# A change to a kernel

A Trainium2 kernel in raw Bass. Each change is traced through the code before it is run; then its result is given, and at the end why.

## The inputs

From the reference program:

~~~python
D_MODEL = 1024
BATCH = 1
SEQ = 256
DEPTH = 2
HEAD_DIM = 64
N_HEADS_DIFF = 4
N_HEADS_DIL = 6
N_HEADS_MOBA = 6
N_HEADS_MIX = N_HEADS_DIFF + N_HEADS_DIL + N_HEADS_MOBA
MIX_WIDTH = N_HEADS_MIX * HEAD_DIM
DIFF_HALF = HEAD_DIM // 2
ROPE_THETA = 500000.0
ROPE_FRACTION = 4
DILATED_PAIRS = ((128, 1), (512, 4), (2048, 16))
MOBA_BLOCK = 256
MOBA_TOPK = 3
MOBA_Q_CHUNK = 64
Q_BLOCK = 128
MEM_LEN = 256
N_HEADS_MEM = 4
MEM_WIDTH = N_HEADS_MEM * HEAD_DIM
D_FF = -(-(8 * D_MODEL) // (3 * 256)) * 256
EPS = 1e-6
kernel_name = "hymba_style_diff_dilated_moba_hybrid"
_drawn_inputs = setup_inputs
def setup_inputs(seed: int = 0) -> dict:
    key = jax.random.key(seed)
    ks = iter(jax.random.split(key, 40))
    def nrm(shape, scale):
        return jax.random.normal(next(ks), shape, dtype=jnp.float32) * scale
    def gain(shape):
        return 1.0 + nrm(shape, 0.02)
    L = DEPTH
    return {
        "x": nrm((BATCH, SEQ, D_MODEL), 1.0),
        "mem": nrm((BATCH, MEM_LEN, D_MODEL), 1.0),
        "positions": jnp.broadcast_to(jnp.arange(SEQ, dtype=jnp.int32)[None, :], (BATCH, SEQ)),
        "norm_mix": gain((L, D_MODEL)),
        "w_in": nrm((L, D_MODEL, 3 * MIX_WIDTH), D_MODEL ** -0.5),
        "qn_diff": gain((L, DIFF_HALF)),
        "kn_diff": gain((L, DIFF_HALF)),
        "lambda_q1": nrm((L, DIFF_HALF), 0.1),
        "lambda_k1": nrm((L, DIFF_HALF), 0.1),
        "lambda_q2": nrm((L, DIFF_HALF), 0.1),
        "lambda_k2": nrm((L, DIFF_HALF), 0.1),
        "subln_diff": gain((L, HEAD_DIM)),
        "qn_dil": gain((L, HEAD_DIM)),
        "kn_dil": gain((L, HEAD_DIM)),
        "qn_moba": gain((L, HEAD_DIM)),
        "kn_moba": gain((L, HEAD_DIM)),
        "w_out": nrm((L, MIX_WIDTH, D_MODEL), MIX_WIDTH ** -0.5),
        "norm_cross": gain((L, D_MODEL)),
        "norm_mem": gain((L, D_MODEL)),
        "w_mq": nrm((L, D_MODEL, MEM_WIDTH), D_MODEL ** -0.5),
        "w_mkv": nrm((L, D_MODEL, 2 * MEM_WIDTH), D_MODEL ** -0.5),
        "qn_mem": gain((L, HEAD_DIM)),
        "kn_mem": gain((L, HEAD_DIM)),
        "w_mo": nrm((L, MEM_WIDTH, D_MODEL), MEM_WIDTH ** -0.5),
        "norm_ffn": gain((L, D_MODEL)),
        "w_gate_up": nrm((L, D_MODEL, 2 * D_FF), D_MODEL ** -0.5),
        "w_down": nrm((L, D_FF, D_MODEL), D_FF ** -0.5),
    }
def setup_inputs(seed=0):
    import zlib
    import numpy as np
    out = dict(_drawn_inputs(seed))
    spreads = {}
    factors = {'norm_mix': 2.747,
     'qn_diff': 6.413,
     'kn_diff': 6.077,
     'lambda_q1': 8.0,
     'subln_diff': 4.376,
     'qn_dil': 8.0,
     'kn_dil': 8.0,
     'qn_moba': 8.0,
     'kn_moba': 8.0,
     'norm_cross': 8.0,
     'norm_mem': 8.0,
     'qn_mem': 8.0,
     'kn_mem': 8.0,
     'norm_ffn': 2.97}
    for name, (base, spread) in spreads.items():
        noise = np.random.default_rng([zlib.crc32(name.encode()), seed]).standard_normal(out[name].shape)
        drawn = base * np.exp(spread * noise) if base else spread * noise
        out[name] = __import__('jax').numpy.asarray(drawn.astype(out[name].dtype))
    for name, factor in factors.items():
        out[name] = (out[name] * factor).astype(out[name].dtype)
    return out
~~~

## The kernel

This version passes the check below. Parts that the changes do not touch are left out, as marked.

~~~python
import math
from contextlib import ExitStack
import numpy as np
import concourse.bass as bass
from concourse import mybir
P = 128
F32 = mybir.dt.float32
F32R = mybir.dt.float32r
I32 = mybir.dt.int32
ALU = mybir.AluOpType
ACT = mybir.ActivationFunctionType
AX_X = mybir.AxisListType.X
D = 1024
SEQ = 256
DEPTH = 2
HD = 64
HEADS = 16
DIFF, DIL, MOBA = 4, 6, 6
# ... lines 19 to 23 left out
T = SEQ // P
KC = D // P
HALF = KC // 2
NCHUNK = 3 * D // 512
FCH = FF // P
# ... lines 29 to 35 stand in the diff
X_MIX, X_CROSS, X_FFN = range(3)
X_BUILDS = 3
G_MIX, G_MEM, G_CROSS, G_FFN = range(4)
SOFTMAXES = [(h, (h % 2) * HD + a * 32, 32) for h in range(DIFF) for a in range(2)]
SOFTMAXES += [(h, (h % 2) * HD, HD) for h in range(DIFF, HEADS)]
NS = len(SOFTMAXES)
DUOS = NS // 2
HEADS_OF = [(d,) if d < DIFF else (2 * d - DIFF, 2 * d - DIFF + 1) for d in range(DUOS)]
NEG = -1.0e30
ROT = (((2 * DIFF, 32, 4, 0, 0), (4, 64, 8, 4 * HD, 8)),
# ... lines 46 to 49 left out
        self.sem, self.per_layer = sem, per_layer
    def at(self, layer, k):
        return layer * self.per_layer + k
def trunk(nc, x, mem, positions, w, gains, consts, out):
    with ExitStack() as ctx:
        def sb(name, shape, dt=F32):
            return ctx.enter_context(nc.sbuf_tensor(name, shape, dt))
        def signal(name, per_layer=1):
            return Signal(ctx.enter_context(nc.semaphore(name)), per_layer)
        raw = [sb(f"raw{s}", [P, 2048]) for s in range(RING)]
        whi = [sb(f"whi{s}", [P, 2048], F32R) for s in range(RING)]
        wlo = [sb(f"wlo{s}", [P, 2048], F32R) for s in range(RING)]
        xs = sb("xs", [P, T, D])
        mem_sb = sb("mem_sb", [P, T, D])
        both = sb("both", [P, 2, KC, SEQ], F32R)
# ... lines 65 to 70 left out
        hhi = nc.alloc_sbuf_tensor_at("hhi", [P, KC, SEQ], F32R, offset=qT_at)
        hlo = nc.alloc_sbuf_tensor_at("hlo", [P, KC, SEQ], F32R, offset=qT_at + 4 * KC * SEQ)
# ... lines 73 to 93 left out
        heads = qkv[:, :, 0:D]
# ... lines 95 to 128 left out
        mx = sb("mx", [P, NS, T])
        nm = sb("nm", [P, NS, T])
        zs = sb("zs", [P, NS, T])
        rz = sb("rz", [P, HEADS, T])
# ... lines 133 to 135 left out
        ps = ctx.enter_context(nc.psum_tensor("ps", [P, 8, 512], F32))
# ... lines 137 to 161 left out
        raw_in = [signal(f"raw_in{s}") for s in range(RING)]
        hi_done = [signal(f"hi_done{s}", FILLS) for s in range(RING)]
        lo_done = [signal(f"lo_done{s}", FILLS) for s in range(RING)]
        used = [signal(f"used{s}", FILLS) for s in range(RING)]
        t0_done = signal("first_tile_summed", 3)
        x_new = signal("x_new", 3 * T * 2)
        ss_done = signal("ss_done", 3)
        rs_ready = signal("rs_ready", 2)
        t_ps = signal("t_ps", 4 * X_BUILDS)
# ... lines 171 to 177 stand in the diff
        tile_done = signal("tile_done", NCHUNK + 1)
# ... lines 179 to 185 stand in the diff
        sqr = signal("sqr", 4)
        reduced = signal("reduced", 4)
        scaled = signal("scaled", 4)
        roped = signal("roped", 2)
        roped_dve = signal("roped_dve", 2)
        qkT_ps = signal("qkT_ps", 8)
        qkT_act = signal("qkT_act", 4)
        qkT_dve = signal("qkT_dve", 4)
        scores = signal("scores", DUOS)
        nmax = signal("nmax", NS)
        probs = signal("probs", NS)
        combined = signal("combined", DIFF)
# ... lines 198 to 204 stand in the diff
        m_pT_act, m_pT_dve = signal("m_pT_act", 1), signal("m_pT_dve", 3)
        m_pT_ps, m_pv = (signal(n, 4) for n in ("m_pT_ps", "m_pv"))
        om_ready, omT_ps, om_hi, om_lo = (signal(n, T) for n in ("om_ready", "omT_ps", "om_hi", "om_lo"))
        diag_ready, row_ps, row_out = (signal(n, 1) for n in ("diag_ready", "row_ps", "row_out"))
# ... lines 209 to 222 left out
        def rotary(part, rot, scratch):
            groups, width, half, col, at = rot
            y = qkv[:, :, part * D + col:part * D + col + groups * width]
            v = y.rearrange("p t (g w) -> p t g w", w=width)[:, :, :, 0:2 * half]
            size = T * groups * 2 * half
            m = [scratch[:, i, 0:size].rearrange("p (t g f) -> p t g f", t=T, f=2 * half) for i in range(2)]
            cos, sin = (tab[:, part, i, :, at:at + 2 * half].unsqueeze(2).to_broadcast((P, T, groups, 2 * half))
                        for i in range(2))
            lo, hi = slice(0, half), slice(half, 2 * half)
            return v, cos, sin, m, lo, hi
        def heads_of_half(part, half):
            return qkv[:, :, part * D + 512 * half:part * D + 512 * half + 512]
        def dmas_before_ffn(s, upto=U_FFN):
            return sum(1 for u in range(upto) if u % RING == s)
        per_layer_dmas = [dmas_before_ffn(s) + PAIRS * (2 if s < 2 else 1) for s in range(RING)]
        def raw_level(layer, u, pair=0):
            s = u % RING
# ... lines 240 to 244 left out
        def fill(u, pair=0):
            return u // RING + pair
        def used_before(layer, u, pair=0):
            return used[u % RING].at(layer, fill(u, pair))
        def used_after(layer, u, pair=0):
            return used[u % RING].at(layer, fill(u, pair) + 1)
        def row_gains(layer, u):
            if u < U_MKV:
                norm, first, n, width = G_MIX, 4 * (u % 2), 4, 512
            elif u < U_OUT:
                norm, first, n, width = G_MEM, 4 * (u - U_MKV), 4, 512
            elif U_MQ <= u < U_MO:
                norm, first, n, width = G_CROSS, 4 * (u - U_MQ), 4, MEM_W
            elif U_FFN <= u < U_FFN + 2:
# ... lines 259 to 270 left out
        def _(sp):
# ... lines 272 to 274 left out
            def load(layer, u, src, pair=0):
                s = u % RING
                if layer or u >= RING:
                    sp.wait_ge(hi_done[s].sem, hi_done[s].at(layer, fill(u, pair)))
                    sp.wait_ge(lo_done[s].sem, lo_done[s].at(layer, fill(u, pair)))
                for dst, part in src:
                    sp.dma_start(dst, part).then_inc(raw_in[s].sem, 16)
            def view(u, k):
                return raw[u % RING][:].rearrange("p (k n) -> p k n", k=k)
            for layer in range(DEPTH):
# ... lines 285 to 291 left out
                for i, c in enumerate(COLUMNS):
# ... lines 293 to 324 left out
        def _(pool):
# ... lines 326 to 372 left out
            for layer in range(DEPTH):
# ... lines 374 to 386 left out
                def rope_q(half):
                    pool.wait_ge(scaled.sem, scaled.at(layer, 2 * half + 1))
# ... lines 389 to 412 left out
        def _(act):
            act.dma_start(g_rows[:].rearrange("p l g k -> p (l g k)"), consts["g_rows"]).then_inc(s_rows.sem, 16)
            act.dma_start(freqs[:], consts["freqs"]).then_inc(s_freq.sem, 16)
            def split_hi(layer, u, pair=0):
                s = u % RING
                if layer == 0 and u == 0 and pair == 0:
                    act.wait_ge(s_rows.sem, 16)
                else:
                    act.wait_ge(raw_in[s].sem, raw_level(layer, u, pair))
                if layer or u >= RING:
                    act.wait_ge(used[s].sem, used_before(layer, u, pair))
                for k, (cols, gain) in enumerate(row_gains(layer, u)):
                    if gain is None:
                        ins = act.activation(whi[s][:, cols], raw[s][:, cols], ACT.Copy)
                    else:
                        if layer == 0 and u == 0:
                            act.wait_ge(s_first[k].sem, 16)
                        ins = act.activation(whi[s][:, cols], raw[s][:, cols], ACT.Copy, scale=gain)
                ins.then_inc(hi_done[s].sem, 1)
# ... lines 432 to 446 left out
            for layer in range(DEPTH):
# ... lines 448 to 460 left out
                def chunk_out(i, t):
                    if t == 0:
                        act.wait_ge(tile_done.sem, tile_done.at(layer, i + 1))
                    else:
                        act.wait_ge(used[(2 * i + 1) % RING].sem, used_after(layer, 2 * i + 1))
# ... lines 466 to 468 left out
                    act.activation(qkv[:, t, 512 * c:512 * c + 512], ps[:, proj_bank(i, t), :], ACT.Copy,
                                   scale=rs[:, 0, t:t + 1]).then_inc(proj_out.sem, 1)
                def square(e):
                    i = QK_CHUNKS[e]
                    act.wait_ge(proj_out.sem, proj_out.at(layer, T * (i + 1)))
# ... lines 474 to 476 left out
                def qkT_out(e):
                    act.wait_ge(qkT_ps.sem, qkT_ps.at(layer, 2 * e + 1))
                    dst, j = (qT, kT)[e % 2], 4 * (e // 2)
                    bank = QKT_BANKS[e][0]
                    if e % 2 == 0:
                        ins = act.activation(dst[:, j:j + 2, :].rearrange("p k n -> p (k n)"), ps[:, bank, :], ACT.Copy)
                    elif e == 1:
                        ins = act.activation(dst[:, j:j + 2, :].rearrange("p k n -> p (k n)"), ps[:, bank, :], ACT.Copy,
                                             scale=k_col[:, layer, 0:1])
                    else:
                        for n in range(2):
                            ins = act.activation(dst[:, j + n, :], ps[:, bank, SEQ * n:SEQ * n + SEQ], ACT.Copy,
                                                 scale=k_col[:, layer, 1 + n:2 + n])
                    ins.then_inc(qkT_act.sem, 1)
                def exps(n):
                    act.wait_ge(nmax.sem, nmax.at(layer, n + 1))
# ... lines 493 to 497 left out
                def probT_out(m):
# ... lines 499 to 501 left out
                    act.activation(probT[m % 3], ps[:, 2, 0:384], ACT.Copy).then_inc(pT_out.sem, 1)
                def square_sub():
                    act.wait_ge(o_read.sem, o_read.at(layer, 1))
                    act.activation(om[:], heads[:, :, 0:DIFF * HD], ACT.Square).then_inc(sub_sq.sem, 1)
# ... lines 506 to 508 left out
                def heads_hi(e):
                    act.wait_ge(h_ps.sem, h_ps.at(layer, e + 1))
                    act.activation(hhi[:, H_CHUNKS[e]:H_CHUNKS[e] + 2, :].rearrange("p k n -> p (k n)"), ps[:, H_BANKS[e], :],
                                   ACT.Copy).then_inc(h_hi.sem, 1)
                def mkv_tile(t):
                    if t == 0:
                        act.wait_ge(tile_done.sem, tile_done.at(layer, NCHUNK + 1))
                    else:
                        act.wait_ge(used[(U_MKV + 1) % RING].sem, used_after(layer, U_MKV + 1))
# ... lines 518 to 521 left out
                for g in range(6, LAST + 1):
                    for i in range(NCHUNK):
# ... lines 524 to 526 left out
                    for t in range(T):
                        if g == 12 * NCHUNK + 9 + 3 * t:
# ... lines 529 to 532 left out
                    for m in range(HEADS):
                        if g == T_AT[m]:
                            probT_out(m)
                    for e in range(4):
                        if g == QKT_AT[e]:
                            qkT_out(e)
                    for d in range(DUOS):
                        for b in range(2):
                            if g == S_AT[d] + b + 1:
                                exps(2 * d + b)
                    for e, i in enumerate(QK_CHUNKS):
                        if g == 12 * i + 12:
                            square(e)
                    if g == SUB_AT:
                        square_sub()
                    for e in range(N_BUILD):
                        if g == HB_AT[e]:
                            heads_hi(e)
                    if g == KM_AT:
                        act.wait_ge(mkv_out.sem, mkv_out.at(layer, T))
                        square_keys()
                    if g % 6 == 0 and g // 6 + 2 < U_MQ:
                        split_hi(layer, g // 6 + 2)
# ... lines 556 to 561 left out
                        for t in range(T):
                            ins = act.activation(sq[:, t * D:(t + 1) * D], mem_sb[:, t, :], ACT.Square,
                                                 accum_out=mem_ss[:, t:t + 1])
                        ins.then_inc(s_memss.sem, 1)
# ... lines 566 to 580 stand in the diff
                    if t == 0:
                        act.wait_ge(mq_sum.sem, mq_sum.at(layer, 1))
                    else:
                        act.wait_ge(used[(U_MQ + 1) % RING].sem, used_after(layer, U_MQ + 1))
# ... lines 585 to 596 left out
                split_hi(layer, U_FFN)
# ... lines 598 to 609 left out
                split_hi(layer, U_FFN + 1)
# ... lines 611 to 619 left out
                split_hi(layer, U_FFN + 2)
                def small_step(pair, b):
                    act.wait_ge(used[(U_FFN + b) % RING].sem, used_after(layer, U_FFN + b, pair))
# ... lines 623 to 632 left out
                split_hi(layer, U_FFN, 1)
                small_step(0, 1)
                silu_step(0, 1)
                split_hi(layer, U_FFN + 1, 1)
                with act.Fori(1, PAIRS - 1) as i:
                    small_step(i, 0)
                    silu_step(i, 0)
                    split_hi(layer, U_FFN + 2, i)
                    split_hi(layer, U_FFN, i + 1)
                    small_step(i, 1)
                    silu_step(i, 1)
                    split_hi(layer, U_FFN + 1, i + 1)
                small_step(PAIRS - 1, 0)
                silu_step(PAIRS - 1, 0)
                split_hi(layer, U_FFN + 2, PAIRS - 1)
                if layer + 1 < DEPTH:
                    split_hi(layer + 1, 0)
                small_step(PAIRS - 1, 1)
                silu_step(PAIRS - 1, 1)
                if layer + 1 < DEPTH:
                    split_hi(layer + 1, 1)
        @block.vector
        def _(dve):
# ... lines 656 to 660 left out
            def split_lo(layer, u, pair=0):
                s = u % RING
                dve.wait_ge(hi_done[s].sem, hi_done[s].at(layer, fill(u, pair) + 1))
                for cols, gain in row_gains(layer, u):
                    hi = whi[s][:, cols].bitcast(F32)
                    if gain is None:
                        ins = dve.tensor_tensor(wlo[s][:, cols], raw[s][:, cols], hi, ALU.subtract)
                    else:
                        ins = dve.scalar_tensor_tensor(wlo[s][:, cols], raw[s][:, cols], gain, hi, ALU.mult, ALU.subtract)
                ins.then_inc(lo_done[s].sem, 1)
# ... lines 671 to 699 left out
            def by_head(a, n):
                return a.rearrange("p t (h d) -> p t h d", h=n)
            def per_head(r, heads):
                return r.unsqueeze(3).to_broadcast((P, T, heads, HD))
            def add_to_x(layer, stage, t, unit, bank, scale=None):
                if t == 0:
                    dve.wait_ge(t0_done.sem, t0_done.at(layer, stage + 1))
                else:
                    dve.wait_ge(used[unit[0] % RING].sem, used_after(layer, *unit))
# ... lines 709 to 736 left out
            for layer in range(DEPTH):
# ... lines 738 to 744 left out
                def reduce_squares(e):
                    part, half = e % 2, e // 2
# ... lines 747 to 750 left out
                def norm_part(e):
                    part, half = e % 2, e // 2
                    dve.wait_ge(reduced.sem, reduced.at(layer, e + 1))
                    n = (12, 8)[half]
                    v = nv[:, 0:T * n].rearrange("p (t g) -> p t g", t=T)
                    sums = g32[:, part]
                    if half == 0:
# ... lines 758 to 765 left out
                    y = heads_of_half(part, half)
                    if half == 0:
# ... lines 768 to 772 left out
                    w = (4, 8)[half]
                    dve.tensor_tensor(z, z, r.unsqueeze(3).to_broadcast((P, T, w, HD)), ALU.mult).then_inc(scaled.sem, 1)
                def rope_k(half):
                    dve.wait_ge(s_tab.sem, s_tab.at(layer, 1))
                    dve.wait_ge(scaled.sem, scaled.at(layer, 2 * half + 2))
                    for i, rot in enumerate(ROT[half]):
# ... lines 779 to 787 left out
                def qkT_out(e):
# ... lines 789 to 791 left out
                    bank = ps[:, QKT_BANKS[e][1], :]
                    if e % 2 == 0:
                        ins = dve.tensor_copy(dst, bank)
                    else:
                        ins = dve.tensor_scalar(dst, bank, k_col[:, layer, 1 + e // 2:2 + e // 2], None, ALU.mult)
                    ins.then_inc(qkT_dve.sem, 1)
                def mask_max(n):
                    head, _, rows = SOFTMAXES[n]
                    kind = 1 if DIFF <= head < DIFF + DIL else 0
# ... lines 801 to 810 left out
                    ins.then_inc(nmax.sem, 1)
# ... lines 812 to 822 left out
                def diff_out():
                    dve.wait_ge(pv.sem, pv.at(layer, DIFF))
                    r = rz[:, 0:DIFF, :]
                    link(dve.reciprocal(r, zs[:, 0:2 * DIFF:2, :]))
                    y = by_head(heads[:, :, 0:DIFF * HD], DIFF)
                    dve.tensor_tensor(y, by_head(ps[:, 3:5, 0:DIFF * HD], DIFF),
                                      per_head(r.rearrange("p h t -> p t h"), DIFF), ALU.mult).then_inc(o_read.sem, 1)
# ... lines 830 to 833 left out
                def sub_norm():
                    variance((sub_sq, by_head(om[:], DIFF)), sub_var)
                def heads_out(m0, m1):
                    dve.wait_ge(pv.sem, pv.at(layer, m1))
# ... lines 838 to 848 stand in the diff
                    dve.tensor_tensor(hlo[:, dst, :].rearrange("p k n -> p (k n)"), ps[:, H_BANKS[e], :],
                                      hhi[:, dst, :].rearrange("p k n -> p (k n)").bitcast(F32), ALU.subtract)\
                       .then_inc(h_lo.sem, 1)
                def add_out0(c, t):
                    if t == 0:
                        dve.wait_ge(out0_done.sem, out0_done.at(layer, c + 1))
                    else:
                        dve.wait_ge(used[(U_OUT + c) % RING].sem, used_after(layer, U_OUT + c))
                    cols = slice(512 * c, 512 * c + 512)
                    dve.tensor_tensor(xs[:, t, cols], ps[:, OUT0_BANKS[2 * c + t], :], xs[:, t, cols], ALU.add)\
                       .then_inc(out0_added.sem, 1)
                def mem_keys():
                    dve.wait_ge(heads_ready.sem, heads_ready.at(layer, 1))
                    variance((km_sq, by_head(sqc[:, :, 0:MEM_W], MEM_HEADS)), km_var)
                for g in range(6, LAST + 1):
# ... lines 864 to 866 left out
                    for d in range(DUOS):
                        if g == S_AT[d]:
                            mask_max(2 * d)
                            mask_max(2 * d + 1)
                        if d < DIFF and g == S_AT[d] + 4:
                            combine(d)
                    for e in range(4):
                        if g == QKT_AT[e]:
                            qkT_out(e)
                        if g == 12 * QK_CHUNKS[e] + 13:
                            reduce_squares(e)
                    if g == V_AT[DIFF - 1] + 1:
# ... lines 879 to 883 left out
                    if layer == 0 and g == MEM_ROOT_AT:
                        dve.wait_ge(s_memss.sem, 1)
                        ask_root(dve.tensor_scalar(nv[:, 0:T], mem_ss[:], 1.0 / D, EPS, ALU.mult, ALU.add))
                        take_root()
# ... lines 888 to 896 stand in the diff
                        split_lo(layer, g // 6 + 2)
                    for e in range(4):
                        if g == CHAIN_AT[e]:
# ... lines 900 to 919 stand in the diff
                def ask_q(t):
                    dve.wait_ge(mq_out.sem, mq_out.at(layer, t + 1))
                    link(dve.tensor_tensor(om[:, t, :], qm[:, t, :], qm[:, t, :], ALU.mult))
# ... lines 923 to 961 left out
                split_lo(layer, U_MO)
# ... lines 963 to 966 left out
                split_lo(layer, U_FFN)
# ... lines 968 to 978 left out
                split_lo(layer, U_FFN + 1)
                split_lo(layer, U_FFN + 2)
# ... lines 981 to 991 left out
                def glu_step(pair, b):
# ... lines 993 to 996 left out
                    if not_first(pair):
                        if b == 0:
                            dve.wait_ge(down_even.sem, down_even.at(layer, pair))
                        else:
                            dve.wait_ge(used[(U_FFN + 2) % RING].sem, used_after(layer, U_FFN + 2, pair - 1))
# ... lines 1002 to 1024 left out
                if layer + 1 < DEPTH:
                    split_lo(layer + 1, 0)
                for t in range(T):
                    add_to_x(layer, 2, t, (U_FFN + 2, PAIRS - 1), lambda t, c: 4 + 2 * c + t, rs[:, 1, :])
                    if layer + 1 < DEPTH and t == 0:
                        split_lo(layer + 1, 1)
# ... lines 1031 to 1033 left out
        def _(pe):
# ... lines 1035 to 1044 left out
            def products(layer, u, tiles, acc, chunks=4, k0=0, first=False, last=False, built=None, done=True, cols=512):
                s = u % RING
                pe.wait_ge(hi_done[s].sem, hi_done[s].at(layer, fill(u) + 1))
                n = min(cols, 512)
                if built is not None:
                    pe.wait_ge(built[0].sem, built[0].at(layer, built[2]))
                parts = [(thi, whi), (thi, wlo), (tlo, whi)]
                if layer == 0 and u < 2:
                    parts = [(thi, whi), (tlo, whi), (thi, wlo)]
                for part, (x_part, w_part) in enumerate(parts):
                    if x_part is tlo and built is not None:
                        pe.wait_ge(built[1].sem, built[1].at(layer, built[2]))
                    if w_part is wlo:
                        pe.wait_ge(lo_done[s].sem, lo_done[s].at(layer, fill(u) + 1))
                    for k in range(chunks):
                        for t in tiles:
                            for c in range(cols // n):
                                a = k * cols + c * n
                                ins = pe.matmul(acc(t, c), x_part[:, k0 + k, t * P:(t + 1) * P], w_part[s][:, a:a + n],
                                                start=first and k == 0 and part == 0,
                                                stop=last and k == chunks - 1 and part == 2)
                if done:
                    ins.then_inc(used[s].sem, 1)
                return ins
            pe.wait_ge(s_ident.sem, 16)
            for layer in range(DEPTH):
                for q in range(2):
                    build_x(layer, X_MIX, q)
                def piece(u, t, part, acc, k0, first, last, sources=(thi, tlo), split=None):
                    s = u % RING
                    hi, lo = sources
                    if layer == 0 and u < 2:
                        x_part, w_part = ((hi, whi), (lo, whi), (hi, wlo))[part]
                    else:
                        x_part, w_part = ((hi, whi), (hi, wlo), (lo, whi))[part]
                    if part == 0:
                        pe.wait_ge(hi_done[s].sem, hi_done[s].at(layer, fill(u) + 1))
                    if w_part is wlo:
                        pe.wait_ge(lo_done[s].sem, lo_done[s].at(layer, fill(u) + 1))
                    if split is not None:
                        if part == 0:
                            pe.wait_ge(split[0].sem, split[0].at(layer, split[2]))
                        if x_part is lo:
                            pe.wait_ge(split[1].sem, split[1].at(layer, split[2]))
                    for k in range(4):
                        ins = pe.matmul(ps[:, acc, :], x_part[:, k0 + k, t * P:(t + 1) * P],
                                        w_part[s][:, 512 * k:512 * k + 512],
                                        start=first and k == 0 and part == 0, stop=last and k == 3 and part == 2)
                    if t == 1 and part == 2:
                        ins.then_inc(used[s].sem, 1)
                    return ins
                def proj_piece(i, h, t, part):
                    if h == part == 0 and T * i + t >= 3:
                        pe.wait_ge(proj_out.sem, proj_out.at(layer, T * i + t - 2))
                    ins = piece(2 * i + h, t, part, proj_bank(i, t), 4 * h, h == 0, h == 1,
# ... lines 1100 to 1102 left out
                def mkv_piece(h, t, part):
                    if h == part == 0:
                        pe.wait_ge(proj_out.sem, proj_out.at(layer, T * NCHUNK - 1 + t))
                        if layer == t == 0:
                            pe.wait_ge(m_lo.sem, 4)
                    ins = piece(U_MKV + h, t, part, MKV_BANKS[t], 4 * h, h == 0, h == 1, (mhi, mlo))
                    if t == 0 and h == 1 and part == 2:
                        ins.then_inc(tile_done.sem, 1)
                def out0_piece(c, t, part):
                    if part == 0:
                        if c == 0:
# ... lines 1114 to 1120 stand in the diff
                    c, p = divmod(g, 12)
                    (h, t), part = divmod(p // 3, 2), p % 3
                    if c == 0 and layer:
                        h, t = t, h
                    if c < NCHUNK:
                        proj_piece(c, h, t, part)
                    elif c == NCHUNK:
# ... lines 1128 to 1133 stand in the diff
                    else:
# ... lines 1135 to 1142 stand in the diff
                        for j in range(2):
                            for t in range(T):
                                a = j * SEQ + t * P
                                c = part * D + (4 * half + 2 * b + j) * P
# ... lines 1147 to 1156 stand in the diff
                        pe.wait_ge(h_lo.sem, h_lo.at(layer, 1))
                    for k in range(2):
                        for t in range(T):
                            a = k * SEQ + t * P
                            c = (H_CHUNKS[e] + k) * P
                            ins = pe.transpose(ps[:, H_BANKS[e], a:a + P], heads[:, t, c:c + P], ident)
                    ins.then_inc(h_ps.sem, 1)
# ... lines 1164 to 1172 left out
                def score(d):
                    if d:
                        pe.wait_ge(nmax.sem, nmax.at(layer, 2 * d))
# ... lines 1176 to 1181 left out
                def transpose_p(m):
                    n = 2 * m if m < DIFF else m + DIFF
                    if m < DIFF:
# ... lines 1185 to 1187 left out
                    if m:
                        pe.wait_ge(pT_out.sem, pT_out.at(layer, m))
# ... lines 1190 to 1192 left out
                def weigh_v(m):
                    pe.wait_ge(pT_out.sem, pT_out.at(layer, m + 1))
                    if m == DIFF:
# ... lines 1196 to 1207 stand in the diff
                        for q in range(2, 4):
                            build_x(layer, X_MIX, q)
                    if layer and g == 3:
                        for q in range(2, 4):
# ... lines 1212 to 1215 left out
                    for m in range(HEADS):
                        if g == V_AT[m]:
                            weigh_v(m)
                    for m in range(0, HEADS, 2):
                        if g == T_AT[m]:
                            transpose_p(m)
                    for d in range(DUOS):
                        if g == S_AT[d]:
                            if d == 0:
                                pe.wait_ge(qkT_act.sem, qkT_act.at(layer, 2))
                                pe.wait_ge(qkT_dve.sem, qkT_dve.at(layer, 2))
                            if d == HALF_DUO:
                                pe.wait_ge(qkT_act.sem, qkT_act.at(layer, 4))
                                pe.wait_ge(qkT_dve.sem, qkT_dve.at(layer, 4))
                            score(d)
                    for m in range(1, HEADS, 2):
                        if g == T_AT[m]:
                            transpose_p(m)
# ... lines 1234 to 1256 stand in the diff
                    for t in range(T):
# ... lines 1258 to 1269 stand in the diff
                    ins.then_inc(sig.sem, 1)
                for t in range(T):
                    if t == 1:
                        pe.wait_ge(kmT_out.sem, kmT_out.at(layer, 1))
# ... lines 1274 to 1277 left out
                    for h in range(2):
                        ins = products(layer, U_MQ + h, (t,), lambda t, _: ps[:, 4 + t, 0:MEM_W], k0=4 * h,
                                       first=h == 0, last=h == 1, done=False, cols=MEM_W,
                                       built=(t_hi, t_lo, 4 * X_CROSS + 2 * t + h + 1))
                        if t == 1:
                            ins.then_inc(used[(U_MQ + h) % RING].sem, 1)
                        elif h == 1:
# ... lines 1285 to 1339 left out
                def gate_up(pair, b):
                    s = (U_FFN + b) % RING
                    pe.wait_ge(hi_done[s].sem, hi_done[s].at(layer, fill(U_FFN + b, pair) + 1))
                    if not_first(pair):
                        pe.wait_ge(gu_done.sem, gu_done.at(layer, pair * 2 + b - 1))
                        for j in range(2):
                            bank = 2 * b + j
                            for k in range(KC):
                                a = (2 * k + j) * P
                                pe.matmul(ps[:, bank, :], whi[s][:, a:a + P], both[:, :, k, :], start=(k == 0), stop=False)
                            if j == 0:
                                pe.wait_ge(lo_done[s].sem, lo_done[s].at(layer, fill(U_FFN + b, pair) + 1))
                            for k in range(KC):
                                a = (2 * k + j) * P
                                ins = pe.matmul(ps[:, bank, 0:256], wlo[s][:, a:a + P], thi[:, k, :], start=False,
                                                stop=(k == KC - 1))
                        ins.then_inc(used[s].sem, 1)
                        return
                    for part, (w_part, x_part) in enumerate(((whi, thi), (wlo, thi), (whi, tlo))):
                        if part == 1:
                            pe.wait_ge(lo_done[s].sem, lo_done[s].at(layer, fill(U_FFN + b, pair) + 1))
                        if part == 2 and b == 0:
                            pe.wait_ge(t_lo.sem, t_lo.at(layer, 4 * X_FFN + 4))
                        for j in range(2):
                            acc = ps[:, 2 * b + j, 0:256] if part < 2 else ps[:, 2 * b + j, 256:512]
                            for k in range(KC):
                                a = (2 * k + j) * P
                                ins = pe.matmul(acc, w_part[s][:, a:a + P], x_part[:, k, :],
                                                start=(k == 0 and part != 1), stop=(k == KC - 1 and part > 0))
                    ins.then_inc(used[s].sem, 1)
                def down(pair, b, first=False, last=False):
                    s = (U_FFN + 2) % RING
                    if b == 0:
                        pe.wait_ge(lo_done[s].sem, lo_done[s].at(layer, fill(U_FFN + 2, pair) + 1))
                    pe.wait_ge(act_lo.sem, act_lo.at(layer, pair * 2 + b + 1))
                    for t in range(T):
                        for c in range(2):
                            a = b * D + c * 512
                            acc = ps[:, 4 + 2 * c + t, :]
                            tok = slice(t * P, (t + 1) * P)
                            pe.matmul(acc, ahi[b][:, tok], whi[s][:, a:a + 512], start=first, stop=False)
                            pe.matmul(acc, ahi[b][:, tok], wlo[s][:, a:a + 512], start=False, stop=False)
                            ins = pe.matmul(acc, alo[b][:, tok], whi[s][:, a:a + 512], start=False, stop=last)
                        if last and t == 0:
                            ins.then_inc(t0_done.sem, 1)
                    ins.then_inc((down_even.sem, used[s].sem)[b], 1)
# ... lines 1386 to 1392 left out
                down(0, 0, first=True)
                with pe.Fori(1, PAIRS) as i:
                    gate_up(i, 0)
                    down(i - 1, 1)
# ... lines 1397 to 1429 stand in the diff
N_TABLE = 6 * P
def not_first(pair):
    return not isinstance(pair, int) or pair > 0
def lam_init(layer):
# ... lines 1434 to 1454 left out
def freq_table():
    parts = [THETA ** (-np.arange(half, dtype=np.float32) / np.float32(half)) for half in (4, 4, 8, 8, 8, 8)]
# ... lines 1457 to 1460 left out
def kernel(**inputs):
# ... lines 1462 to 1470 left out
    def rotated(kind):
        return np.concatenate([np.asarray(inputs[f"{kind}_{n}"])[:, 0:2 * half] for n, half in zip(kinds, (4, 8, 8))], axis=1)
    def unrotated(kind):
        cols = []
        for n, half in zip(kinds, (4, 8, 8)):
            a = np.array(inputs[f"{kind}_{n}"])
            a[:, 0:2 * half] = 1.0
# ... lines 1478 to 1496 left out
~~~

## The check

Each version is built for the chip and then run in the instruction-level simulator with its race detector on. The run must end, and the outputs must be finite and agree with the reference within bounds. A version can fail by a data race, a semaphore race, a deadlock, NaN or inf, wrong values, a read of memory that it has not written, or a refusal by the build. The simulator fills memory that was never written with NaN and refuses most reads of bytes that still belong to an earlier tile.

## Change 1, to the kernel above

~~~diff
--- before.py
+++ after.py
@@ -29,7 +29,7 @@
 PAIRS = FCH // 2
 RING = 3
 U_QKV, U_MKV, U_OUT, U_MQ, U_MO, U_FFN = 0, 12, 14, 18, 20, 21
-COLUMNS = (0, 2, 4, 1, 3, 5)
+COLUMNS = (0, 2, 1, 3, 4, 5)
 UNITS = U_FFN + 3 * PAIRS
 FILLS = UNITS // RING
 assert UNITS % RING == 0 and U_FFN % RING == 0
@@ -171,7 +171,7 @@
         t_hi = signal("t_hi", 4 * X_BUILDS)
         t_lo = signal("t_lo", 4 * X_BUILDS)
         m_ps, m_hi, m_lo = (signal(n) for n in ("mem_transposed", "mem_hi", "mem_lo"))
-        heads_ready = signal("heads_ready", 2)
+        heads_ready = signal("heads_ready", 1)
         h_ps = signal("h_ps", 4)
         h_hi = signal("h_hi", 4)
         h_lo = signal("h_lo", 4)
@@ -179,7 +179,7 @@
         proj_out = signal("proj_out", T * NCHUNK)
         mkv_out = signal("mkv_out", T)
         out0_done = signal("out0_done", 2)
-        out0_added = signal("out0_added", 4)
+        out0_added = signal("out0_added", 3)
         km_ready = signal("km_ready", 1)
         mq_sum = signal("mq_sum", 1)
         mq_out = signal("mq_out", T)
@@ -198,7 +198,7 @@
         pT_ps = signal("pT_ps", HEADS)
         pT_out = signal("pT_out", HEADS)
         pv = signal("pv", HEADS)
-        o_read = signal("o_read", 2)
+        o_read = signal("o_read", 4)
         kmT_ps, kmT_out = signal("kmT_ps", 1), signal("kmT_out", 1)
         qmT_ps, qmT_out = signal("qmT_ps", T), signal("qmT_out", T)
         m_scores, m_max, m_probs = (signal(n, 4) for n in ("m_scores", "m_max", "m_probs"))
@@ -566,15 +566,14 @@
                     if layer == 0 and g == LAM_AT + 3:
                         act.wait_ge(s_lam.sem, 1)
                         act.activation(lam_exp[:], lam_dot[:], ACT.Exp).then_inc(s_lam.sem, 1)
-                heads_hi(2)
                 heads_hi(3)
-                split_hi(layer, 18)
                 act.wait_ge(kmT_ps.sem, kmT_ps.at(layer, 1))
                 act.activation(kmT[:].rearrange("p j n -> p (j n)"), ps[:, 3, :], ACT.Copy)\
                     .then_inc(kmT_out.sem, 1)
-                split_hi(layer, 19)
                 for q in range(2):
                     x_hi(layer, X_CROSS, q)
+                split_hi(layer, 18)
+                split_hi(layer, 19)
                 squares_of_x(layer, 1, 0)
                 split_hi(layer, 20)
                 def query_out(t):
@@ -838,11 +837,11 @@
                     dve.wait_ge(probs.sem, probs.at(layer, DIFF + m1))
                     r = rz[:, m0:m1, :]
                     link(dve.reciprocal(r, zs[:, DIFF + m0:DIFF + m1, :]))
-                    a = (m0 % 8) * HD
                     n = m1 - m0
-                    return dve.tensor_tensor(by_head(heads[:, :, m0 * HD:m1 * HD], n),
-                                             by_head(ps[:, 3:5, a:a + n * HD], n),
-                                             per_head(r.rearrange("p h t -> p t h"), n), ALU.mult)
+                    bank, a = pv_place(m0)
+                    dve.tensor_tensor(by_head(heads[:, :, m0 * HD:m1 * HD], n),
+                                      by_head(ps[:, bank:bank + 2, a:a + n * HD], n),
+                                      per_head(r.rearrange("p h t -> p t h"), n), ALU.mult).then_inc(o_read.sem, 1)
                 def heads_lo(e):
                     dve.wait_ge(h_hi.sem, h_hi.at(layer, e + 1))
                     dst = slice(H_CHUNKS[e], H_CHUNKS[e] + 2)
@@ -888,9 +887,10 @@
                         dve.tensor_copy(mem_r[:], ny[:, 0:T]).then_inc(s_memr.sem, 1)
                     if g == SUB_AT:
                         sub_norm()
-                    if g == V_AT[7] + 1:
-                        heads_out(DIFF, 8).then_inc(o_read.sem, 1)
-                    for e in range(2):
+                    for m in (8, 12):
+                        if g == V_AT[m - 1] + 1:
+                            heads_out(m - 4, m)
+                    for e in range(N_BUILD):
                         if g == HB_AT[e]:
                             heads_lo(e)
                     if g % 6 == 1 and g // 6 + 2 < DVE_LO:
@@ -900,20 +900,19 @@
                             norm_part(e)
                             if e % 2:
                                 rope_k(e // 2)
-                    for n in range(4):
+                    for n in range(3):
                         if g == 12 * (NCHUNK + 1) + 3 * n + 3:
                             add_out0(n // 2, n % 2)
                     if g == KM_AT:
                         mem_keys()
-                heads_out(8, HEADS).then_inc(heads_ready.sem, 1)
-                heads_lo(2)
+                heads_out(12, HEADS)
                 heads_lo(3)
-                split_lo(layer, U_MQ)
                 for t in range(T):
                     add_to_x(layer, 0, t, (U_OUT + 3,), lambda t, c: OUT1_BANKS[t][c])
                     for q in (2 * t, 2 * t + 1):
                         x_lo(layer, X_CROSS, q)
                     if t == 0:
+                        split_lo(layer, U_MQ)
                         split_lo(layer, U_MQ + 1)
                 dve.wait_ge(ss_done.sem, ss_done.at(layer, 2))
                 link(dve.tensor_scalar(var_x[:], ss[:], EPS / D, EPS * EPS, ALU.mult, ALU.add))
@@ -1114,7 +1113,7 @@
                             pe.wait_ge(mkv_out.sem, mkv_out.at(layer, t + 1))
                         elif t == 1:
                             pe.wait_ge(out0_added.sem, out0_added.at(layer, 1))
-                    ins = piece(U_OUT + c, t, part, OUT0_BANKS[2 * c + t], 0, True, True, (hhi, hlo), (h_hi, h_lo, 2))
+                    ins = piece(U_OUT + c, t, part, OUT0_BANKS[2 * c + t], 0, True, not (c == t == 1), (hhi, hlo), (h_hi, h_lo, 2))
                     if t == 0 and part == 2:
                         ins.then_inc(out0_done.sem, 1)
                 def filler(g):
@@ -1128,6 +1127,28 @@
                         mkv_piece(h, t, part)
                     else:
                         out0_piece(h, t, part)
+                def out1_half(c, t, part, half):
+                    s = (U_OUT + 2 + c) % RING
+                    acc = ps[:, OUT1_BANKS[t][c], :]
+                    opens = not (c == t == 1)
+                    if half == part == 0:
+                        pe.wait_ge(hi_done[s].sem, hi_done[s].at(layer, fill(U_OUT + 2 + c) + 1))
+                        n = ((2, None), (3, None))[t][c]
+                        if n is not None:
+                            pe.wait_ge(out0_added.sem, out0_added.at(layer, n))
+                    if part == 0:
+                        pe.wait_ge(h_hi.sem, h_hi.at(layer, 3 + half))
+                    if part == 2:
+                        pe.wait_ge(h_lo.sem, h_lo.at(layer, 3 + half))
+                    x_part, w_part = ((hhi, whi), (hhi, wlo), (hlo, whi))[part]
+                    if w_part is wlo:
+                        pe.wait_ge(lo_done[s].sem, lo_done[s].at(layer, fill(U_OUT + 2 + c) + 1))
+                    for k in (2 * half, 2 * half + 1):
+                        ins = pe.matmul(acc, x_part[:, 4 + k, t * P:(t + 1) * P], w_part[s][:, 512 * k:512 * k + 512],
+                                        start=opens and part == k == 0, stop=half == 1 and part == 2 and k == 3)
+                    if t == 1 and part == 2 and half == 1:
+                        ins.then_inc(used[s].sem, 1)
+                    return ins
                 def transpose_qk(e):
                     if e % 2 == 0:
                         pe.wait_ge(roped.sem, roped.at(layer, e // 2 + 1))
@@ -1135,8 +1156,6 @@
                         pe.wait_ge(roped_dve.sem, roped_dve.at(layer, e // 2 + 1))
                     part, half = e % 2, e // 2
                     for b in range(2):
-                        if e == 2 and b == 0:
-                            pe.wait_ge(nmax.sem, nmax.at(layer, 2 * HALF_DUO))
                         if e == 3:
                             sig = (qkT_act, qkT_dve)[b]
                             pe.wait_ge(sig.sem, sig.at(layer, 3))
@@ -1147,10 +1166,10 @@
                                 ins = pe.transpose(ps[:, QKT_BANKS[e][b], a:a + P], qkv[:, t, c:c + P], ident)
                         ins.then_inc(qkT_ps.sem, 1)
                 def build_heads(e):
-                    if e == 1:
-                        pe.wait_ge(o_read.sem, o_read.at(layer, 2))
-                    else:
-                        pe.wait_ge(heads_ready.sem, heads_ready.at(layer, e // 2 + 1))
+                    if e:
+                        pe.wait_ge(o_read.sem, o_read.at(layer, e + 1))
+                    else:
+                        pe.wait_ge(heads_ready.sem, heads_ready.at(layer, 1))
                     if e == 0:
                         pe.wait_ge(proj_out.sem, proj_out.at(layer, T * NCHUNK - 2))
                     elif e == 1:
@@ -1196,12 +1215,19 @@
                         pe.wait_ge(o_read.sem, o_read.at(layer, 1))
                     if m == 8:
                         pe.wait_ge(o_read.sem, o_read.at(layer, 2))
+                    if m == 12:
+                        pe.wait_ge(nmax.sem, nmax.at(layer, NS))
+                    if m == 0:
+                        pe.wait_ge(qkT_act.sem, qkT_act.at(layer, 4))
+                        pe.wait_ge(qkT_dve.sem, qkT_dve.at(layer, 4))
+                    if m % 8 == 0:
+                        pe.wait_ge(proj_out.sem, proj_out.at(layer, T * (NCHUNK - 1 + m // 8)))
                     p = probT[m % 3]
-                    a = (m % 8) * HD
+                    bank, a = pv_place(m)
                     v = qkv[:, :, 2 * D + m * HD:2 * D + (m + 1) * HD]
-                    pe.matmul(ps[:, 3, a:a + HD], p[:, 0:P], v[:, 0, :], start=True, stop=True)
-                    pe.matmul(ps[:, 4, a:a + HD], p[:, P:2 * P], v[:, 0, :], start=True, stop=False)
-                    pe.matmul(ps[:, 4, a:a + HD], p[:, 2 * P:3 * P], v[:, 1, :], start=False, stop=True)\
+                    pe.matmul(ps[:, bank, a:a + HD], p[:, 0:P], v[:, 0, :], start=True, stop=True)
+                    pe.matmul(ps[:, bank + 1, a:a + HD], p[:, P:2 * P], v[:, 0, :], start=True, stop=False)
+                    pe.matmul(ps[:, bank + 1, a:a + HD], p[:, 2 * P:3 * P], v[:, 1, :], start=False, stop=True)\
                       .then_inc(pv.sem, 1)
                 for g in range(LAST + 1):
                     if layer == 0 and g == 0:
@@ -1234,23 +1260,18 @@
                     for e in range(4):
                         if g == QKT_AT[e]:
                             transpose_qk(e)
-                    for e in range(2):
+                    for e in range(N_BUILD):
                         if g == HB_AT[e]:
                             build_heads(e)
                     if g < FILLERS:
                         filler(g)
-                pe.wait_ge(pT_out.sem, pT_out.at(layer, HEADS))
-                build_heads(2)
+                    elif g < FILLERS + 3 * len(OUT1_EARLY):
+                        (c, t), part = OUT1_EARLY[(g - FILLERS) // 3], (g - FILLERS) % 3
+                        out1_half(c, t, part, 0)
                 build_heads(3)
-                def out1_piece(c, t, part):
-                    if part == 0:
-                        n = ((2, None), (3, 4))[t][c]
-                        if n is not None:
-                            pe.wait_ge(out0_added.sem, out0_added.at(layer, n))
-                    return piece(U_OUT + 2 + c, t, part, OUT1_BANKS[t][c], 4, True, True, (hhi, hlo), (h_hi, h_lo, 4))
                 for c in range(2):
                     for part in range(3):
-                        ins = out1_piece(c, 0, part)
+                        ins = out1_half(c, 0, part, 1)
                 ins.then_inc(t0_done.sem, 1)
                 pe.wait_ge(km_ready.sem, km_ready.at(layer, 1))
                 for j in range(2):
@@ -1258,12 +1279,16 @@
                         a = j * SEQ + t * P
                         ins = pe.transpose(ps[:, 3, a:a + P], kvm[:, t, j * P:(j + 1) * P], ident)
                 ins.then_inc(kmT_ps.sem, 1)
-                for part in range(3):
-                    out1_piece(0, 1, part)
+                for part in range(2):
+                    out0_piece(1, 1, part)
                 for q in range(2):
                     build_x(layer, X_CROSS, q)
+                out0_piece(1, 1, 2)
                 for part in range(3):
-                    out1_piece(1, 1, part)
+                    out1_half(0, 1, part, 1)
+                for half in range(2):
+                    for part in range(3):
+                        out1_half(1, 1, part, half)
                 def transpose_pair(src, t, bank, col, sig):
                     for j in range(2):
                         ins = pe.transpose(ps[:, bank, col + j * P:col + (j + 1) * P], src[:, t, j * P:(j + 1) * P], ident)
@@ -1397,33 +1422,36 @@
                     gate_up(i, 1)
                     down(i, 0)
                 down(PAIRS - 1, 1, last=True)
-FILLERS = 12 * (NCHUNK + 2)
-QK_CHUNKS = (0, 1, 3, 4)
-CHAIN_AT = (14, 26, 50, 62)
-QKT_AT = (29, 36, 68, 70)
-S_AT = (38, 43, 48, 52, 56, 60, 73, 79, 83, 87)
-T_AT = (46, 51, 56, 60, 64, 65, 68, 69, 78, 79, 83, 84, 88, 89, 92, 93)
-V_AT = (48, 53, 58, 62, 66, 67, 71, 71, 81, 81, 86, 86, 91, 91, 95, 95)
-SUB_AT = 66
+FILLERS = 12 * (NCHUNK + 1) + 9
+OUT1_EARLY = ((0, 0), (1, 0), (0, 1))
+QK_CHUNKS = (0, 1, 2, 3)
+CHAIN_AT = (14, 26, 38, 50)
+QKT_AT = (29, 36, 53, 59)
+S_AT = (38, 43, 48, 53, 58, 63, 67, 71, 75, 79)
+T_AT = (46, 51, 56, 62, 64, 65, 69, 70, 73, 74, 77, 78, 81, 82, 85, 86)
+V_AT = (61, 62, 63, 66, 69, 70, 74, 74, 77, 78, 81, 81, 84, 85, 88, 89)
+SUB_AT = 68
 MEM_AT = (22, 23, 24, 25)
 MEM_SQ_AT = 20
-HB_AT = (78, 80)
-KM_AT = 90
-N_BUILD = 2
+HB_AT = (78, 80, 85)
+KM_AT = 89
+N_BUILD = 3
 LAM_AT = 34
 MEM_ROOT_AT = 24
-LAST = max(FILLERS, V_AT[-1])
+LAST = max(FILLERS + 3 * len(OUT1_EARLY) - 1, V_AT[-1])
 PROJ_BANKS = (6, 7, 5)
 X_BANKS = {X_MIX: (0, 1, 2, 3), X_CROSS: (0, 1, 2, 3), X_FFN: (6, 7, 4, 5)}
 MKV_BANKS = (7, 5)
 MEM_BANKS = (0, 1, 2, 3)
 OUT0_BANKS = (7, 5, 6, 7)
 OUT1_BANKS = ((5, 4), (6, 7))
-H_BANKS = (6, 6, 2, 3)
+H_BANKS = (6, 6, 3, 2)
 H_CHUNKS = (0, 2, 4, 6)
-QKT_BANKS = ((0, 1), (3, 4), (0, 1), (0, 1))
+QKT_BANKS = ((0, 1), (3, 4), (3, 4), (3, 4))
 DVE_LO = U_MQ
 HALF_DUO = DIFF + (8 - DIFF) // 2
+def pv_place(m):
+    return (3, (m % 8) * HD) if m < 12 else (0, (m - 12) * HD)
 def proj_bank(i, t):
     return PROJ_BANKS[(T * i + t) % 3]
 N_SMALL = 3 * HD + 4 * 32
~~~

### Trace

1. Hunks in order.
- `COLUMNS` becomes (0,2,1,3,4,5).
- `heads_ready` goes from 2 to 1 per layer, `out0_added` from 4 to 3, `o_read` from 2 to 4.
- ACT tail: `heads_hi(2)` leaves it; `split_hi` 18 and 19 move behind the cross `x_hi` calls.
- DVE `heads_out`: bank from `pv_place`, increments `o_read`; calls for (4,8), (8,12), (12,16).
- DVE: three `add_out0`, three looped `heads_lo`; `split_lo(U_MQ)` moves inside t==0.
- PE: `out0_piece` leaves (1,1) unstopped; new `out1_half`; `transpose_qk(2)` loses its `nmax` wait; `build_heads` waits `o_read`.
- PE `weigh_v`: new waits, banks 3/4 or 0/1. The tail loses the `pT_out` wait and is reordered.
- Tables: timings, `OUT1_EARLY`, `H_BANKS` (6,6,3,2), `QKT_BANKS` with (3,4) for e=2 and 3.

2. Do columns and chunks agree? `QK_CHUNKS` (0,1,2,3) gives columns 0, 2, 1, 3: q low, k low, q high, k high, matching `part, half = e % 2, e // 2`. V is chunks 4 and 5. `square` falls at g=12,24,36,48, `reduce_squares` at 13,25,37,49, `norm_part` at 14,26,38,50, transposes at 29,36,53,59. Each follows its producer. The relative order of these DVE steps is kept (e0, mem root 24, e1, e2, e3, sub 68, keys 89), so an unseen Pool sequence need not change.

3. Is V present before `weigh_v`? V for heads 0..7 is chunk 4, written by ACT `chunk_out(4, t)`. `weigh_v(0)` waits `proj_out` at 2*(5+0)=10, both tiles of chunk 4; m=8 waits 12, chunk 5. PE finishes chunk 4 at g=59 and `weigh_v(0)` is at 61, so PE has already issued what ACT needs. Closed.

4. Banks 3 and 4. e=1 uses them at g=36. e=2 rewrites them at 53; was e=1 read? `score(0)` at g=38 waits `qkT_act` 2 and `qkT_dve` 2, earlier on PE. e=3 waits `sig.at(layer, 3)` for b=0 (bank 3, ACT) and b=1 (bank 4, DVE), the exact readers. `weigh_v(0)` waits both at 4. `weigh_v(4)` waits `o_read` 1 (`diff_out`, g=67, after V_AT[3]=66). `weigh_v(8)` at 77 waits `o_read` 2, DVE g=75, which needs `pv` 8 from g=74. Ordered.

5. Banks 0 and 1. Scores and softmax reads leave at `nmax`; the old e=2 relied on that same signal to reuse them. `weigh_v(12)` at 84 waits `nmax` NS=20; the last `mask_max` is at 79. The next writer is cross `build_x`, after `build_heads(3)`, which waits `o_read` 4, that is `heads_out(12, 16)`. Its operand is `ps[:, 0:2, 0:256]`, the place of m=12..15. No overlap remains.

6. The probT ring of 3: copy m needs weigh m-3. m=3: T 62, V[0] 61. m=6: T 69, V[3] 66. m=9: T 74, V[6] 74, and `weigh_v` stands first in the PE body. m=15: T 86, V[12] 84. Every V_AT[m] follows its T_AT[m] (V[0]=61/46, V[7]=74/70, V[15]=89/86). Diff combines fall at 42,47,52,57 before transposes 46,51,56,62. For m=4, exps(8) is at 59 and T is 64; m=14: exps(18) 80, T 85. The rest of `exps` (493-497) is left out; with four buffers exps(12) at 68 follows T of n=8 at 64, and exps(19) at 81 follows T of n=15 at 78, so no cycle shows.

7. hhi and hlo lie from `qT_at` on. `heads_hi(2)` at 85 writes chunks 4,5; is a score still to read q there? The last score is at g=79 and ACT waits `h_ps` 3, set by later PE work. `heads_lo(2)` waits `h_hi` 3. The heads columns 512..767 overwrite q, transposed at 53; `heads_out(8, 12)` waits `pv` 12, later on PE. Closed.

8. `H_BANKS`: e=0 bank 6 is free at `proj_out` 10 (index 9 is bank 6). e=1 waits `h_lo` 1. e=2 bank 3 waits `o_read` 3, after the last read of the m<12 sums. e=3 bank 2: the removed `pT_out` wait guarded `probT_out(15)`; `weigh_v(15)` at g=89 waits `pT_out` 16 first. Covered. kmT rewrites bank 3 after `out1_half` part 2 waited `h_lo` 3.

9. Output products. FILLERS=93: g 84..92 run out0 (0,0) bank 7, (0,1) bank 5, (1,0) bank 6. Adds fall at 87,90,93, LAST=101, three increments. (1,0) writes bank 6 only after (0,0) part 2 waited `h_lo` 2. Early halves at 93..101: (0,0) bank 5 waits `out0_added` 2; (1,0) bank 4 is clear since `o_read` 3; (0,1) bank 6 waits 3. Starts occur only at half 0, k 0. half=0 takes chunks 4,5, half=1 chunks 6,7, weight rows k 0..3: complete.

10. Bank 7, t=1, c=1: is one contribution lost? `out0_piece(1,1,·)` waits `out0_added` 1 and starts the bank; `opens` is false for the later halves, so they add. The Trainium skill's PSUM page says a start clears the bits of its own bank only; the calls between go to banks 0, 1 and 6. The stop comes on half 1, part 2, k 3. `add_to_x` for t=1 waits used of unit 17 and reads banks 6 and 7, so the missing fourth `add_out0` is made up.

11. Deadlock in the tail? Unit 15 is used only after cross `build_x` q=0,1. That needs DVE `add_to_x` t=0, which needs `t0_done`, given earlier by PE. DVE then meets `split_lo(U_MQ)`, waiting for ACT `split_hi(18)`, which needs used of 15: PE `out0_piece(1, 1, 2)`, just after `build_x`. ACT has put x_hi first, so it reaches it. `split_hi(19)` needs used of 16, from `out1_half(0, 1, 2, 1)`, whose wait (`h_lo` 4) is met. DVE then does t=1, needing used of 17, which PE gives without DVE. With the old place of split 18 a cycle would exist; the move breaks it. In the loop, unit 16 splits at 84/85 after used of 13 at 83; unit 17 at 90/91 after used of 14 at 89.

12. Semaphore counts: `o_read` gets 1+2+1=4 per layer, all from DVE; `h_ps`, `h_hi`, `h_lo` stay at 4. `heads_ready` loses the visible second increment; its first is in left-out lines, and both printed waits ask for 1. `square_keys` at 89 follows `mkv_tile(1)` at 84.

13. No fault follows from the printed lines. Riskiest access: the PV sums for m>=12 in the score banks, closed by `pe.wait_ge(nmax.sem, nmax.at(layer, NS))` and on the far side by `o_read` 4 in `build_heads(3)`. The residual doubt lies in the left-out Pool sequence and scratch buffers under the new timing. The forecast is a pass.

Verdict before the run: it passes the check (chance of passing: 86 in 100).

### Result

The version passed the check.

## Why change 1 passed

A near version failed with a data race:

~~~text
PsumBankConflict: PSUM bank conflict (core 0): Activation READ(ps) and the earlier PE WRITE(ps) both use PSUM bank 2, partitions 0-31, and nothing orders them: the earlier instruction is PE instruction #543 and engine Activation is only synchronized with PE instructions through #539.
Prior Instruction I-3412 :  PE Matmult out=[dt.float32@ps_set+1408:[[4096, 128], [1, 128]]] in=[dt.float32@ident_sb_set:[[128, 128], [1, 128]], dt.float32@qkv_set+3712:[[6144, 128], [1, 128]]] start_tensor_calc=True stop_tensor_calc=True is_transpose=True tile_size=(128, 128) tile_position=(0, 0)  update:S[h_ps]++1
[cut]
~~~

From that version to this one:

~~~diff
--- before.py
+++ after.py
@@ -1446,5 +1446,5 @@
 OUT0_BANKS = (7, 5, 6, 7)
 OUT1_BANKS = ((5, 4), (6, 7))
-H_BANKS = (6, 6, 2, 3)
+H_BANKS = (6, 6, 3, 2)
 H_CHUNKS = (0, 2, 4, 6)
 QKT_BANKS = ((0, 1), (3, 4), (3, 4), (3, 4))
~~~

The easiest place to break was the early `build_heads(2)` at g=85. In the same PE trip `transpose_p(14)` comes first (`T_AT[14]` is 85), and ACT copies its result with `act.activation(probT[m % 3], ps[:, 2, 0:384], ACT.Copy)`. A heads transpose into bank 2 there races that copy.

`H_BANKS = (6, 6, 3, 2)` sends e=2 to bank 3. Its last PV sums, m 8 to 11, were read by `heads_out(8, 12)`, and `build_heads(2)` waits `o_read` 3 for that. Bank 2 goes to e=3, issued after `weigh_v(15)` at g=89 waited `pT_out` 16, the last copy.

The near version had (6, 6, 2, 3). Its message names a PE transpose at `ps_set+1408`, bank 2 column 384, with `h_ps` incremented: the last of the four for one e. ACT was synchronized only through #539, before those four. The ACT read is not identified; it is likely `probT_out(14)`. Columns 384 to 511 do not overlap 0 to 383, yet the Trainium skill's PSUM page says two engines collide per bank and 32-partition quadrant whatever the address. The kernel before the change was protected by the tail's `pT_out` wait at `HEADS`, ahead of `build_heads(2)`.

On a chip. No chip run of this version is shown, and a pass in the simulator leaves that open.

The trace in hindsight. The forecast was right. Step 8 decided it: e=2 in bank 3 behind `o_read` 3, and e=3 in bank 2 behind `weigh_v(15)`'s wait on `pT_out` 16, covering the removed wait. Steps 9 to 11 recount correctly, for example FILLERS 93, LAST 101 and three adds at 87, 90 and 93. Step 13 put the greatest risk at the PV sums of m>=12 in banks 0 and 1; the near run shows bank 2 as a place where a one-line slip fails. Step 6 assumed four exps buffers, and step 2 an unchanged Pool sequence, from left-out lines; the pass settles both doubts for the simulator only.

To carry over. When transposes move from a kernel's tail into its pipelined loop, list for each destination PSUM bank the last reader on another engine and find the wait on that reader before the new write. Count by bank and quadrant, since disjoint columns do not help.
